# A change to a kernel

A Trainium2 kernel in raw Bass. Each change is traced through the code before it is run; then its result is given, and at the end why.

## The inputs

From the reference program:

~~~python
D_MODEL = 1024
BATCH = 1
SEQ = 512
DEPTH = 1
CHUNK = 64
Q_BLOCK = 128
HEAD_DIM = 64
N_DIFF_HEADS = 4
N_SB_HEADS = 8
DIFF_WIDTH = N_DIFF_HEADS * 2 * HEAD_DIM
SB_WIDTH = N_SB_HEADS * HEAD_DIM
MIX_WIDTH = DIFF_WIDTH + SB_WIDTH
IN_WIDTH = 3 * MIX_WIDTH
D_FF = 4 * D_MODEL
ROPE_THETA = 10000.0
NORM_EPS = 1e-6
N_MOD = 6
DEPTH_2 = 2
N_MIXERS = 2
EXPAND = 2
D_INNER = EXPAND * D_MODEL
CONV_WIDTH = 31
CONV_IN_PROJ = 3 * D_INNER
RET_HEADS = 4
RET_QK_DIM = D_MODEL // RET_HEADS
RET_V_DIM = D_INNER // RET_HEADS
RET_IN_PROJ = 2 * RET_HEADS * RET_QK_DIM + 2 * D_INNER
CHUNK_2 = 128
ROPE_BASE = 10000.0
EPS = 1e-6
N_CONV_LAYERS = (DEPTH_2 + 1) // 2
N_RET_LAYERS = DEPTH_2 // 2
_first_inputs = second_inputs
_narrow_inputs = second_inputs
M_HEADS = 8
M_DQK = 64
M_DV = 128
M_QK = M_HEADS * M_DQK
M_V = M_HEADS * M_DV
M_CONV = 4
S_HEADDIM = 64
S_INNER = D_MODEL
S_HEADS = S_INNER // S_HEADDIM
S_GROUPS = 4
S_STATE = 128
S_CONV = 4
D_FF_3 = 2752
FFN_CONV = 3
def setup_inputs(seed=0):
    out = dict(first_inputs(seed))
    for name, value in second_inputs(seed + 1).items():
        if name != "x":
            out[name + "_2"] = value
    for name, value in third_inputs(seed + 2).items():
        if name != "x":
            out[name + "_3"] = value
    return out
def setup_inputs(seed=0):
    import zlib
    import numpy as np
    out = dict(_drawn_inputs(seed))
    spreads = {}
    factors = {'mix_norm_g': 3.235, 'lambda_q1': 5.858, 'lambda_k2': 8.0, 'diff_subln_g': 4.43}
    for name, (base, spread) in spreads.items():
        noise = np.random.default_rng([zlib.crc32(name.encode()), seed]).standard_normal(out[name].shape)
        drawn = base * np.exp(spread * noise) if base else spread * noise
        out[name] = __import__('jax').numpy.asarray(drawn.astype(out[name].dtype))
    for name, factor in factors.items():
        out[name] = (out[name] * factor).astype(out[name].dtype)
    return out
~~~

## The kernel

This version passes the check below. Parts that the changes do not touch are left out, as marked.

~~~python
import math
from contextlib import ExitStack, contextmanager
import concourse.bass as bass
import numpy as np
from concourse import mybir
F32 = mybir.dt.float32
F32R = mybir.dt.float32r
I32 = mybir.dt.int32
ALU = mybir.AluOpType
ACT = mybir.ActivationFunctionType
AX_X = mybir.AxisListType.X
ds = bass.ds
P = 128
S = 512
NB = S // P
# ... lines 16 to 25 left out
M_HEADS, M_CONV = 8, 4
# ... lines 27 to 30 left out
CONST_SQ = ["ident", "ones", "rot", "diff_mask", "strict", "strict_neg", "neg_upper", "neg_ones", "causal_neg"]
def constants():
# ... lines 33 to 42 left out
    sq = {
        "ident": np.eye(P, dtype=f),
# ... lines 45 to 47 left out
        "strict": (row < col).astype(f),
# ... lines 49 to 53 left out
    squares = np.concatenate([sq[n] for n in CONST_SQ], 1)
# ... lines 55 to 80 left out
def col(st, name, c, rows=P):
# ... lines 82 to 135 left out
        before = meeting(nc, f"{name}{n}")
# ... lines 137 to 158 left out
def load_parts(nc, st, t):
# ... lines 160 to 167 left out
    moves, r, st.col0 = [], 0, {}
# ... lines 169 to 171 left out
        st.col0[name] = r
        full = n // P
        at = 0
# ... lines 175 to 220 left out
    def _(act):
# ... lines 222 to 227 left out
        for n, (name, h) in enumerate((("m_i_bias_3", M_HEADS), ("m_f_bias_3", M_HEADS),
# ... lines 229 to 235 left out
    def _(act):
        act.wait_ge(lam_done, 1)
        act.activation(st.small[:, 2:4], st.small[:, 0:2], ACT.Exp).then_inc(lam_done, 1)
# ... lines 239 to 242 left out
    def _(pe):
        pe.wait_ge(squares_in, 16)
        pe.wait_ge(x_in, 16)
        for c in range(KC):
            if c >= 4:
                pe.wait_ge(x_out, c - 3)
            for b in range(NB):
                mm = pe.transpose(st.PS[:, c % 4, b * P:(b + 1) * P], xt[:, b, c * P:(c + 1) * P], st.ident)
            mm.then_inc(xt_turned, 1)
    @columns.tensor
    def _(pe):
        pe.wait_ge(rows_in, 16 * len(moves))
        for s in range(8):
            mm = pe.transpose(st.PS[:, 4 + s // 4, (s % 4) * P:(s % 4) * P + used[s]],
                              rows[0:used[s], s, :], st.ident[0:used[s], 0:used[s]])
# ... lines 258 to 260 left out
    def _(dve):
# ... lines 262 to 264 left out
        for k, name in enumerate(("ident", "causal_neg", "strict_neg")):
            dve.tensor_copy(st.round_sq[:, k, :], st.sq[name])
# ... lines 267 to 271 left out
    def _(dve):
# ... lines 273 to 276 left out
        dve.tensor_reduce(st.small[:, 0:1], lam[:, 4, :], AX_X, ALU.add)
        dve.tensor_reduce(st.small[:, 1:2], lam[:, 5, :], AX_X, ALU.add).then_inc(lam_done, 1)
# ... lines 279 to 281 left out
        dve.tensor_scalar(st.neg_lam, st.small[:, 4:5], -LAMBDA_INIT, None, ALU.add)
        dve.tensor_scalar(st.subln, col(st, "diff_subln_g", 0), 1.0 - LAMBDA_INIT, None, ALU.mult)
    return part, columns, lam_part
def modulation_parts(nc, st, t, c_act):
# ... lines 286 to 342 left out
    def accumulate(dve, tile, even, odd):
        for k in range(KC):
# ... lines 345 to 347 left out
            else:
                dve.scalar_tensor_tensor(a, tile[:, k, :], silu_c[:, k:k + 1], a, ALU.mult, ALU.add)
# ... lines 350 to 361 left out
    def bias_and_gain(dve, a, b, norm, name):
        dve.tensor_tensor(st.mod[:, a:b], st.PS[:, 6, a:b],
                          st.params[:, st.col0["ada_b"] + a:st.col0["ada_b"] + b], ALU.add)
        dve.drain()
        g = st.params[:, st.col0[name]:st.col0[name] + KC]
        dve.scalar_tensor_tensor(st.gain[:, norm * KC:(norm + 1) * KC],
                                 st.mod[:, 24 * norm + 8:24 * norm + 16], 1.0, g, ALU.add, ALU.mult)
# ... lines 369 to 375 left out
    def _(dve):
        dve.drain()
        with dve.Fori(0, later // N) as i:
            for s in range(N):
# ... lines 380 to 383 left out
                dve.tensor_tensor(even.rearrange("p a n -> p (a n)"), even.rearrange("p a n -> p (a n)"), odd_sum, ALU.add)
# ... lines 385 to 398 left out
def norm_part(nc, st, name, src, width, eps, gain, shift=None, out=None, split=None, centre=False,
# ... lines 400 to 408 left out
    NSQ = 4
    TOTAL, SUMSQ = (st.PS[:, k, :] for k in banks)
    sq = scratch[:, 0:NSQ, :]
# ... lines 412 to 417 left out
    def _(pe):
# ... lines 419 to 425 left out
        for c in range(n):
            pe.wait_ge(squared, c + 1)
            pe.matmul(SUMSQ, st.ones, sq[:, c % NSQ, :], start=(c == 0), stop=(c == n - 1)).then_inc(added, 1)
    @part.scalar
    def _(act):
        act.drain()
        for c in range(n):
# ... lines 433 to 438 left out
            act.activation(sq[:, c % NSQ, :], src[c], ACT.Square).then_inc(squared, 1)
        act.wait_ge(added, n)
        act.activation(sq[:, 0, :], SUMSQ, ACT.Ln, bias=st.eps_col(eps), scale=1.0 / width)
        act.drain()
        act.activation(rstd, sq[:, 0, :], ACT.Exp, scale=-0.5).then_inc(rstd_in, 1)
# ... lines 444 to 462 left out
    def _(dve):
# ... lines 464 to 472 left out
        def lo(c):
            dve.wait_ge(hi_in, c + 1)
            dve.scalar_tensor_tensor(split[1][c], y[c], shift[c] if b_folded else 0.0,
                                     split[0][c].bitcast(F32), ALU.add, ALU.subtract).then_inc(lo_in, 1)
# ... lines 477 to 520 left out
        at = [q for q, ph in enumerate(self.phases) if ph.dve]
        return i * len(at) + (self.post0 + at.index(p) + 1)
    def staged_at(self, i, p):
        at = [q for q, ph in enumerate(self.phases) if ph.stages]
        return i * len(at) + (self.stage0 + at.index(p) + 1)
    def made_at(self, i, p):
        at = [q for q, ph in enumerate(self.phases) if ph.halves]
# ... lines 528 to 585 left out
        before = sum((g.base + q) % 2 == slot for q in range(p))
# ... lines 587 to 727 left out
def to_chunks(st, c0, func=ACT.Copy, scale=1.0, step=4):
# ... lines 729 to 744 left out
def add_to_x(st, gate=None, x_scale=1.0):
    def dve(e, acc, i, p):
        for b in range(2):
            x = st.X[:, ds(i * 4 + (2 * p + b), 1), :]
            a = acc[:, b:b + 1, :]
            if gate is not None:
                ins = e.scalar_tensor_tensor(x, a, gate[:, ds(i * 4 + (2 * p + b), 1)], x, ALU.mult, ALU.add)
            else:
                ins = e.scalar_tensor_tensor(x, x, x_scale, a, ALU.mult, ALU.add)
# ... lines 754 to 757 left out
def rope_part(nc, st, t):
# ... lines 759 to 766 left out
    def _(pe):
        for c in range(8):
            if c >= 4:
                pe.wait_ge(by_sin, c - 3)
            pe.matmul(st.PS[:, c % 4, :], st.sq["rot"], st.A[:, c, :], start=True, stop=True).then_inc(rotated, 1)
# ... lines 772 to 778 left out
    def _(dve):
        dve.wait_ge(tables_in, 16)
        for c in range(8):
# ... lines 782 to 785 left out
            dve.tensor_tensor(st.A[:, c, :], st.A[:, c, :], st.spare[:, 2 + c % 2, :], ALU.add).then_inc(done, 1)
            dve.drain()
    return part
def attention_part(nc, st):
    ctx = ExitStack()
    (scored, maxed, exped, weighted, turned, wt_copied, summed, squared, ss_in, rstd_in, head_out) = sems(
        nc, ctx, "diff", "scored maxed exped weighted turned wt_copied summed squared ss rstd head_out")
# ... lines 793 to 811 left out
    def _(pe):
        def scores(n):
            h, qb = divmod(n, NB)
            if n >= 1:
                pe.wait_ge(exped, n)
# ... lines 817 to 820 left out
        def turn(n):
# ... lines 822 to 827 left out
            for kb in range(qb + 1):
                mm = pe.transpose(TURNED[:, kb * P:(kb + 1) * P], E(n, 0)[:, kb * P:(kb + 1) * P], st.ident)
# ... lines 830 to 844 left out
        def logits(h):
# ... lines 846 to 848 left out
            for b in range(NB):
                mm = pe.matmul(area(Z, b), st.A[half, 16 + c, b * P:(b + 1) * P], st.A[half, 12 + c, b * P:S],
                               start=(b != 3), stop=True, skip_group_check=True)
            mm.then_inc(z_in, 1)
        def suffix_sums(h):
            pe.wait_ge(sp_in, h + 1)
            for b in range(NB):
                for i in range(b, NB):
                    pe.matmul(area(Z, b, i), st.sq["neg_upper"] if i == b else st.sq["neg_ones"],
                              area(SP, i), start=False, stop=False, skip_group_check=True)
                mm = pe.matmul(area(Z, b)[:, 0:P], st.ident_r, st.strict_neg_r,
                               start=False, stop=True, skip_group_check=True)
            mm.then_inc(suffixed, 1)
        def values(h):
# ... lines 863 to 866 left out
            for b in range(NB):
                mm = pe.matmul(S_OUT[half, b * P:S], st.A[:, 20 + b, h * 64:(h + 1) * 64], area(AW, b),
                               start=(b == 0), stop=(b == NB - 1), skip_group_check=True)
# ... lines 870 to 889 left out
    def _(act):
        def softplus(h):
# ... lines 892 to 896 left out
            act.activation(L, L, ACT.Exp, scale=-1.0)
            act.drain()
            act.activation(L, L, ACT.Ln, bias=1.0).then_inc(logged, 1)
        def attend(h):
# ... lines 901 to 903 left out
            act.activation(AW, Z, ACT.Exp).then_inc(a_in, 1)
# ... lines 905 to 907 left out
        def exps(n):
# ... lines 909 to 912 left out
            for m in range(2):
                act.activation(E(n, m)[:, 0:w], SCORES(m)[:, 0:w], ACT.Exp, bias=cols(n)[:, 2 + m:3 + m],
                               scale=scale, accum_out=cols(n)[:, 4 + m:5 + m])
            act.drain().then_inc(exped, 1)
# ... lines 917 to 925 left out
        def head_rstd(h):
# ... lines 927 to 931 left out
            act.activation(RSTD, LN, ACT.Exp, scale=-0.5).then_inc(rstd_in, 1)
# ... lines 933 to 951 left out
    def _(dve):
        def add_max(h):
# ... lines 954 to 956 left out
            dve.scalar_tensor_tensor(SP, Z, 0.0, L, ALU.max, ALU.add)
            dve.drain()
            for b in range(NB):
                ins = dve.tensor_tensor(area(SP, b)[:, 0:P], area(SP, b)[:, 0:P], st.sq["strict"], ALU.mult)
            dve.drain().then_inc(sp_in, 1)
        def maxima(n):
            dve.wait_ge(scored, n + 1)
            w = (n % NB + 1) * P
            for m in range(2):
                dve.tensor_tensor(SCORES(m)[:, w - P:w], SCORES(m)[:, w - P:w], st.sq["diff_mask"], ALU.add)
# ... lines 967 to 970 left out
        def weights(n):
            dve.wait_ge(exped, n + 1)
# ... lines 973 to 978 left out
            dve.scalar_tensor_tensor(E(n, 0)[:, 0:w], E(n, 1)[:, 0:w], cols(n)[:, 8:9], E(n, 0)[:, 0:w],
                                     ALU.mult, ALU.add).then_inc(weighted, 1)
# ... lines 981 to 994 left out
def rotary_parts(nc, st, t, memory_free, chunk_ready):
# ... lines 996 to 1011 left out
    def _(dve):
# ... lines 1013 to 1017 left out
        dve.tensor_scalar(turns, ang, 1.0 / (2.0 * math.pi), ROUND, ALU.mult, ALU.add)
        dve.drain()
        dve.tensor_scalar(turns, turns, -ROUND, None, ALU.add)
        for part in TWO_PI:
            dve.drain()
            dve.scalar_tensor_tensor(ang, turns, -part, ang, ALU.mult, ALU.add)
# ... lines 1024 to 1026 left out
    def _(dve):
# ... lines 1028 to 1030 left out
        dve.tensor_scalar(cos, cos, -2.0, 1.0, ALU.mult, ALU.add)
        dve.drain()
        for n in range(8):
# ... lines 1034 to 1041 left out
            dve.tensor_tensor(x2, R(2), R(3), ALU.add)
            dve.drain()
    return tables, sines, turn
def retention_part(nc, st, t):
# ... lines 1046 to 1049 left out
    W = lambda b: st.spare[:, 4 + b, :]
# ... lines 1051 to 1056 left out
    def _(pe):
        for h in range(RET_HEADS):
# ... lines 1059 to 1069 left out
            for e in range(4):
                for b in range(NB):
                    mm = pe.matmul(st.PS[:, 2 + e, b * P:S], st.A[:, 16 + 4 * b + h, e * P:(e + 1) * P],
                                   W(b)[:, 0:S - b * P], start=(b == 0), stop=(b == NB - 1), skip_group_check=True)
# ... lines 1074 to 1079 left out
    def _(act):
        for h in range(RET_HEADS):
# ... lines 1082 to 1089 left out
            act.activation(SQ(h)[1], SQ(h)[0], ACT.Exp, scale=-0.5).then_inc(rstd_in, 1)
    @part.vector
    def _(dve):
# ... lines 1093 to 1098 left out
        for h in range(RET_HEADS):
            for b in range(NB):
# ... lines 1101 to 1104 left out
                dve.tensor_tensor(W(b)[:, 0:S - b * P], st.PS[:, n % 2, 0:S - b * P],
# ... lines 1106 to 1110 left out
def heads_with_one(st):
    flat = st.A[:, 8:17, :].rearrange("p c n -> p (c n)")
    return flat[:, 0:NB * M_HEADS * (P + 1)].rearrange("p (b h n) -> p b h n", b=NB, h=M_HEADS)
# ... lines 1114 to 1117 left out
    return act
def gates_parts(nc, st, rows_ready):
    ctx = ExitStack()
    biased, logged, scanned, turned, m_ready, floor_in = sems(nc, ctx, "gates", "biased logged scanned turned m floor")
    hs = slice(0, M_HEADS)
    g_i, g_f, t1, t2, F, negM, floor, one = (st.A[hs, c, :] for c in range(24, 32))
    part, rest = Part(ctx), Part(ExitStack())
    @part.vector
    def _(dve):
        dve.memset(one, 1.0)
        dve.wait_ge(*rows_ready())
        dve.tensor_scalar(g_i, g_i, st.heads[hs, 0:1], None, ALU.add)
        dve.tensor_scalar(g_f, g_f, st.heads[hs, 1:2], None, ALU.add).then_inc(biased, 1)
        dve.wait_ge(logged, 1)
        dve.drain()
        dve.scalar_tensor_tensor(t2, g_f, 0.0, t1, ALU.min, ALU.subtract)
        dve.drain()
        dve.tensor_tensor_scan(F, one, t2, 0.0, ALU.mult, ALU.add)
        dve.drain()
        dve.tensor_tensor(g_i, g_i, F, ALU.subtract).then_inc(scanned, 1)
        dve.drain()
        dve.tensor_tensor_scan(t1, g_i, g_i, MASKED, ALU.max, ALU.max)
        dve.drain()
        dve.tensor_scalar(negM, t1, -1.0, None, ALU.mult)
        dve.tensor_tensor(t2, F, t1, ALU.add).then_inc(m_ready, 1)
    @rest.vector
    def _(dve):
        dve.drain()
        dve.memset(st.Bh[:, 0:2, :].bitcast(F32), 0.0)
        dve.memset(heads_with_one(st)[:, :, :, P], 1.0)
        dve.drain()
        dve.tensor_copy(st.Bh[hs, 0, :], negM)
        dve.drain()
        dve.tensor_tensor(st.Bh[hs, 1, :], negM, st.Bh[hs, 0, :].bitcast(F32), ALU.subtract)
        dve.wait_ge(turned, 1)
        dve.tensor_copy(st.cols[:, 0:16 * NB].rearrange("p (b n h) -> p n b h", b=NB, n=2),
                        st.PS[:, 6, 0:2 * NB * M_HEADS].rearrange("p (n b h) -> p n b h", n=2, b=NB))
    @part.scalar
    def _(act):
        act.wait_ge(biased, 1)
        act.activation(t1, g_f, ACT.Abs)
        act.drain()
        act.activation(t1, t1, ACT.Exp, scale=-1.0)
        act.drain()
        act.activation(t1, t1, ACT.Ln, bias=1.0).then_inc(logged, 1)
        act.wait_ge(m_ready, 1)
        act.activation(floor, t2, ACT.Exp, scale=-1.0).then_inc(floor_in, 1)
    @rest.tensor
    def _(pe):
        pe.wait_ge(scanned, 1)
        pe.wait_ge(floor_in, 1)
        for n, rows in enumerate((g_i, floor)):
            for b in range(NB):
                at = (n * NB + b) * M_HEADS
                mm = pe.transpose(st.PS[:, 6, at:at + M_HEADS], rows[:, b * P:(b + 1) * P], st.ident[hs, hs])
        mm.then_inc(turned, 1)
    return part, rest
def mlstm_part(nc, st):
    ctx = ExitStack()
    (scored, spread, exped, weighted, pv_done, kept, squared, measured, rstd_in, scaled, turned, head_out) = sems(
        nc, ctx, "ml", "scored spread exped weighted pv kept squared measured rstd scaled turned head_out")
    V = heads_with_one(st)
    W = lambda h, b: st.spare[:, 4 + 8 * (h % 2) + b, :]
    O = lambda h: st.A[:, 17 + h, :]
    negM = st.Bh[:, 0:2, :]
    SQ = lambda h, q: st.A[:, 25 + 2 * (h % 2), q * P:(q + 1) * P]
    table = lambda k: st.A[:, 26, 32 * k:32 * k + 32]
    SS, T, LN, R, FLOOR = (table(k) for k in range(5))
    at = lambda b: slice(b * P, S)
    pick = lambda h: st.ident_r[:, h:h + 1].to_broadcast([P, P])
    num = st.PS[:, 4:6, 0:2 * (P + 1)].rearrange("p c (a n) -> p c a n", a=2)
    GROUP = 4
    group = lambda a, g: a[:, NB * GROUP * g:NB * GROUP * (g + 1)]
    part = Part(ctx)
    @part.tensor
    def _(pe):
        def score(h, b):
            c, half = h // 2, slice(64 * (h % 2), 64 * (h % 2) + 64)
            n = NB * h + b
            if n >= 2:
# ... lines 1198 to 1208 stand in the diff
            pe.wait_ge(weighted, NB * (h + 1))
            for q in range(NB):
                for b in range(q + 1):
                    mm = pe.matmul(num[:, q // 2, q % 2, :], W(h, b)[:, q * P:(q + 1) * P], V[:, b, h, :],
                                   start=(b == 0), stop=(b == q))
            mm.then_inc(pv_done, 1)
        def turn(h):
            pe.wait_ge(scaled, h + 1)
            if h >= 2:
                pe.wait_ge(head_out, h - 1)
# ... lines 1219 to 1227 stand in the diff
                    turn(b - 1)
        values(M_HEADS - 1)
        for h in range(GROUP - 1, M_HEADS):
            turn(h)
    @part.scalar
    def _(act):
        def squares(h):
            act.wait_ge(kept, h + 1)
            if h >= 2:
                act.wait_ge(squared, h - 1)
            for q in range(NB):
                ins = act.activation(SQ(h, q), O(h)[:, q * P:(q + 1) * P], ACT.Square,
                                     accum_out=SS[:, NB * h + q:NB * h + q + 1])
            ins.then_inc(squared, 1)
        def rstd(g):
            act.wait_ge(measured, g + 1)
            act.activation(group(LN, g), group(LN, g), ACT.Ln)
            act.drain()
            act.activation(group(R, g), group(LN, g), ACT.Exp, scale=-0.5).then_inc(rstd_in, 1)
        def out(h):
            act.wait_ge(turned, h + 1)
            act.activation(O(h), st.PS[:, 6 + h % 2, :], ACT.Copy,
# ... lines 1250 to 1259 stand in the diff
                if h == M_HEADS - 1 and b >= 2:
                    out(b - 2)
            if h:
                squares(h - 1)
        squares(M_HEADS - 1)
        rstd(1)
        for h in range(2, M_HEADS):
            out(h)
    @part.vector
    def _(dve):
        def keep(h):
            dve.wait_ge(pv_done, h + 1)
            dve.tensor_copy(O(h).rearrange("p (c a n) -> p c a n", c=2, a=2), num[:, :, :, 0:P])
            cols = slice(NB * h, NB * h + NB)
            dve.tensor_scalar(T[:, cols].rearrange("p (c a) -> p c a", c=2), num[:, :, :, P], 1e-3, None, ALU.mult)
            dve.drain().then_inc(kept, 1)
        def measure(g):
            dve.wait_ge(squared, GROUP * (g + 1))
            dve.tensor_tensor(group(T, g), group(T, g), group(T, g), ALU.mult)
            dve.drain()
            dve.tensor_tensor(group(T, g), group(T, g), group(FLOOR, g), ALU.max)
            dve.drain()
            dve.scalar_tensor_tensor(group(LN, g), group(SS, g), 1.0 / P, group(T, g),
                                     ALU.mult, ALU.add).then_inc(measured, 1)
        def scale(h):
            dve.wait_ge(rstd_in, h // GROUP + 1)
            for q in range(NB):
                o = O(h)[:, q * P:(q + 1) * P]
                ins = dve.tensor_scalar(o, o, R[:, NB * h + q:NB * h + q + 1], None, ALU.mult)
            ins.then_inc(scaled, 1)
        floors = st.cols[:, 0:16 * NB].rearrange("p (b n) -> p n b", b=NB)[:, M_HEADS:2 * M_HEADS, :]
        dve.tensor_scalar(FLOOR.rearrange("p (h b) -> p h b", b=NB), floors, 1e12, 1e-3, ALU.min, ALU.mult)
# ... lines 1292 to 1302 stand in the diff
                    keep(h - 1)
                    if h == GROUP + 1:
                        measure(0)
                if h == GROUP + 2:
                    scale(b)
        keep(M_HEADS - 1)
        measure(1)
        for h in range(GROUP, M_HEADS):
            scale(h)
    return part
CUMSUM_AT = [(1, 0), (2, 0), (3, 0), (2, 3 * P)]
def steps_parts(nc, st, rows_ready):
    ctx = ExitStack()
    biased, logged, rate_in, dt_in, summed, turned, free = sems(nc, ctx, "steps", "biased logged rate dt summed turned free")
    hs = slice(0, S_HEADS)
    y, t1, one, dt, a = (st.A[hs, c, :] for c in range(5))
    part, rest = Part(ctx), Part(ExitStack())
    @part.vector
    def _(dve):
        dve.drain().then_inc(free, 1)
        dve.memset(st.Bl[:, 1:8, :].bitcast(F32), 0.0)
        dve.wait_ge(*rows_ready())
        dve.memset(one, 1.0)
        dve.tensor_scalar(y, y, st.heads[hs, 2:3], None, ALU.add).then_inc(biased, 1)
        dve.wait_ge(logged, 1)
        dve.drain()
        dve.scalar_tensor_tensor(dt, y, 0.0, t1, ALU.max, ALU.add).then_inc(dt_in, 1)
        dve.wait_ge(rate_in, 1)
        dve.drain()
        dve.tensor_scalar(a, dt, st.heads[hs, 4:5], -1.0, ALU.mult, ALU.mult)
        dve.drain()
        for b, (c, at) in enumerate(CUMSUM_AT):
            n = S - b * P
            dve.tensor_tensor_scan(st.spare[hs, c, at:at + n], one[:, 0:n], a[:, b * P:S], 0.0, ALU.mult, ALU.add)
        dve.drain().then_inc(summed, 1)
        for b, (c, at) in enumerate(CUMSUM_AT):
            n = S - b * P
            dve.tensor_copy(st.Bl[hs, c, at:at + n], st.spare[hs, c, at:at + n])
        dve.drain()
        for b, (c, at) in enumerate(CUMSUM_AT):
            n = S - b * P
            dve.tensor_tensor(st.Bl[hs, c + 4, at:at + n], st.spare[hs, c, at:at + n],
                              st.Bl[hs, c, at:at + n].bitcast(F32), ALU.subtract)
    @rest.vector
    def _(dve):
        dve.wait_ge(turned, 1)
        dve.tensor_scalar(st.cols[:, 0:64], st.PS[:, 6, 0:64], -1.0, None, ALU.mult)
        dve.tensor_copy(st.cols[:, 64:128], st.PS[:, 7, 0:64])
    @part.scalar
    def _(act):
        act.wait_ge(free, 1)
        act.activation(st.heads[hs, 4:5], st.heads[hs, 3:4], ACT.Exp).then_inc(rate_in, 1)
        act.wait_ge(biased, 1)
        act.activation(t1, y, ACT.Abs)
        act.drain()
        act.activation(t1, t1, ACT.Exp, scale=-1.0)
        act.drain()
        act.activation(t1, t1, ACT.Ln, bias=1.0).then_inc(logged, 1)
    @rest.tensor
    def _(pe):
        pe.wait_ge(dt_in, 1)
        pe.wait_ge(summed, 1)
        for b, (c, at) in enumerate(CUMSUM_AT):
            pe.transpose(st.PS[:, 6, 16 * b:16 * b + 16], st.spare[hs, c, at:at + P], st.ident[hs, hs])
            mm = pe.transpose(st.PS[:, 7, 16 * b:16 * b + 16], dt[:, b * P:(b + 1) * P], st.ident[hs, hs])
        mm.then_inc(turned, 1)
    return part, rest
def mamba_inputs_part(nc, st):
    ctx = ExitStack()
    turned, scaled = sems(nc, ctx, "mx", "turned scaled")
    XT = st.A[:, 0:8, :].rearrange("p (b c) n -> p b (c n)", b=NB)
    part = Part(ctx)
    @part.tensor
    def _(pe):
        for c in range(8):
            if c >= 4:
                pe.wait_ge(scaled, c - 3)
            for b in range(NB):
                mm = pe.transpose(st.PS[:, c % 4, b * P:(b + 1) * P], st.A[:, 16 + c, b * P:(b + 1) * P], st.ident)
            mm.then_inc(turned, 1)
    @part.vector
    def _(dve):
        for c in range(8):
            dve.wait_ge(turned, c + 1)
            for b in range(NB):
                for r in range(2):
# ... lines 1389 to 1394 left out
def mamba_part(nc, st):
    ctx = ExitStack()
    cb_in, spread, exped, weighted, pv_done, pair_out = sems(nc, ctx, "mb", "cb spread exped weighted pv pair_out")
    XT = st.A[:, 0:8, :].rearrange("p (b c) n -> p b (c n)", b=NB)
    W = lambda h, b: st.spare[:, 4 * (h % 2) + b, :]
    at = lambda b: slice(b * P, S)
    R = S_HEADS // S_GROUPS
    pick = lambda h: st.ident_r[:, h:h + 1].to_broadcast([P, P])
    part = Part(ctx)
    @part.tensor
    def _(pe):
        def spread_sums(h, b):
            n = NB * h + b
            if n >= 2:
                pe.wait_ge(exped, n - 1)
            k, c0 = CUMSUM_AT[b]
            for half_of in range(2):
                pe.matmul(st.PS[:, 4 + n % 2, at(b)], pick(h),
                          st.Bl[:, k + 4 * half_of, c0:c0 + S - b * P],
                          start=(half_of == 0), stop=False, skip_group_check=True)
            pe.matmul(st.PS[:, 4 + n % 2, b * P:(b + 1) * P], st.ident_r, st.causal_neg_r,
                      start=False, stop=True, skip_group_check=True).then_inc(spread, 1)
        def values(h):
# ... lines 1418 to 1420 left out
            for b in range(NB):
                pe.wait_ge(weighted, NB * h + b + 1)
                mm = pe.matmul(st.PS[half, 6 + c % 2, at(b)], XT[:, b, h * 64:(h + 1) * 64], W(h, b)[:, at(b)],
                               start=(b == 0), stop=(b == NB - 1), skip_group_check=True)
# ... lines 1425 to 1442 left out
    def _(act):
        for h in range(S_HEADS):
            for b in range(NB):
                n = NB * h + b
                act.wait_ge(spread, n + 1)
                if h >= 2:
                    act.wait_ge(pv_done, h - 1)
                act.activation(W(h, b)[:, at(b)], st.PS[:, 4 + n % 2, at(b)], ACT.Exp,
                               bias=st.cols[:, 16 * b + h:16 * b + h + 1]).then_inc(exped, 1)
    @part.vector
    def _(dve):
        for h in range(S_HEADS):
            for b in range(NB):
                n = NB * h + b
                dve.wait_ge(cb_in, NB * (h // R) + b + 1)
                dve.wait_ge(exped, n + 1)
                dve.tensor_tensor(W(h, b)[:, at(b)], W(h, b)[:, at(b)], st.PS[:, b, at(b)],
                                  ALU.mult).then_inc(weighted, 1)
            for c in [h // 2 - 1] if h and h % 2 == 0 else [h // 2] if h == S_HEADS - 1 else []:
                dve.wait_ge(pv_done, 2 * c + 2)
                dve.scalar_tensor_tensor(st.A[:, 16 + c, :], st.A[:, 16 + c, :], st.skip[:, c:c + 1],
                                         st.PS[:, 6 + c % 2, :], ALU.mult, ALU.add).then_inc(pair_out, 1)
    return part
def group_norm_part(nc, st, src, gain, hi, lo, src_ready):
# ... lines 1467 to 1478 left out
    def _(act):
# ... lines 1480 to 1486 left out
        for g in range(S_GROUPS):
            act.activation(SQ(2 * g), SQ(2 * g), ACT.Exp, scale=-0.5).then_inc(rstd_in, 1)
# ... lines 1489 to 1502 left out
def store_part(nc, st, out):
# ... lines 1504 to 1508 left out
    def _(pe):
        for b in range(NB):
            for c in range(KC):
                mm = pe.transpose(st.PS[:, 2 * b + c // 4, (c % 4) * P:(c % 4 + 1) * P],
                                  st.X[:, c, b * P:(b + 1) * P], st.ident)
# ... lines 1514 to 1533 left out
def short_conv(st, e, out, acc, taps, weight, rows):
    for back in range(taps):
        for b, m in enumerate(rows):
# ... lines 1537 to 1539 left out
            else:
                ins = e.scalar_tensor_tensor(out[0:m, b, back:S], acc[0:m, b, 0:S - back], w,
                                             out[0:m, b, back:S], ALU.mult, ALU.add)
# ... lines 1543 to 1545 left out
def param(st, name, c, m=P):
    return st.params[0:m, ds(c + st.col0[name], 1)]
def conv_tiles(st, w, rhs, n, col0, dst, name, bias, taps, first=0):
# ... lines 1549 to 1557 left out
def conv_module_steps(nc, st, w, rhs):
# ... lines 1559 to 1603 left out
    def add_products(e, i, p):
# ... lines 1605 to 1608 left out
        for half in (p % 3,) if not isinstance(i, int) or i < 4 else (0, 1):
# ... lines 1610 to 1612 left out
            for k in range(1, BESIDE // 2) if half == 0 else range(BESIDE // 2, BESIDE):
                ins = e.tensor_tensor(pool_sum, pool_sum, PROD[k], ALU.add)
# ... lines 1615 to 1619 left out
    def conv(e, i, p):
        h = p // 3
        for k in range(BESIDE + 2, CONV_K):
            for b in range(2):
# ... lines 1624 to 1626 left out
                e.scalar_tensor_tensor(s, U[:, b, k:k + S], wts[:, k, b:b + 1], s, ALU.mult, ALU.add)
# ... lines 1628 to 1631 left out
        e.tensor_tensor(halfway, sums[:, 0:2, :], pool_sum, ALU.add)
        e.drain()
        e.tensor_tensor(st.A[:, ds(i * 4 + 2 * h, 2), :], halfway, sums[:, 2:4, :], ALU.add).then_inc(summed, 2)
# ... lines 1635 to 1648 left out
def gated_ffn_steps(nc, st, t, H, B, first_ready):
# ... lines 1650 to 1652 left out
    def pair(g, j0, rounds, width, ready):
# ... lines 1654 to 1665 left out
        def product(e, acc, i, p):
# ... lines 1667 to 1670 left out
            for b, m in enumerate(rows):
                e.scalar_tensor_tensor(at(val, b, m), at(val, b, m), param(st, "fvb", chunk(i, b), m),
                                       at(gate, b, m), ALU.add, ALU.mult)
# ... lines 1674 to 1698 left out
def program(nc, t, out, stop=None):
    ctx = ExitStack()
    st = Store()
# ... lines 1702 to 1705 left out
    with ctx:
        base = -(-nc.sbuf_base // 32) * 32
        st.Bh, st.Bl = sb("Bh", [P, KC, S], F32R), sb("Bl", [P, KC, S], F32R)
        st.spare = nc.alloc_sbuf_tensor_at("spare", [P, 2 * KC, S], F32, offset=base)
        assert nc.sbuf_base >= base + 2 * KC * S * 4
        st.X = sb("X", [P, KC, S])
        st.A = sb("A", [P, 32, S])
        st.raw = sb("raw", [P, 8, S])
        st.Wh, st.Wl = sb("Wh", [P, SLOTS, KC, TW], F32R), sb("Wl", [P, SLOTS, KC, TW], F32R)
        st.Hh, st.Hl = sb("Hh", [P, KC, S], F32R), sb("Hl", [P, KC, S], F32R)
        st.params = sb("params", [P, 8 * P])
        st.squares = sb("squares", [P, len(CONST_SQ), P])
        st.round_sq = sb("round_sq", [P, 3, P], F32R)
        st.ident_r, st.causal_neg_r, st.strict_neg_r = (st.round_sq[:, k, :] for k in range(3))
        st.small = sb("small", [P, 16])
        st.cols = sb("cols", [P, 128])
        mod = sb("mod", [P, 64])
        st.heads = sb("heads", [16, 8])
        st.skip = sb("skip", [P, 8])
        st.inv_freq = sb("inv_freq", [P, 1])
        misc = sb("misc", [P, 8])
        st.extra = sb("extra", [P, 2, S])
        st.PS = ctx.enter_context(nc.psum_tensor("PS", [P, 8, S], F32))
        st.mod, st.gain = mod[:, 0:48], mod[:, 48:64]
        st.neg_lam, st.subln = misc[:, 0:1], misc[:, 1:2]
        st.eps = {1e-6: misc[:, 2:3], 1e-5: misc[:, 3:4]}
        st.eps_col = lambda e: st.eps[e]
        st.sq = {n: st.squares[:, k, :] for k, n in enumerate(CONST_SQ)}
        st.ident, st.ones = st.sq["ident"], st.sq["ones"]
        st.raw_slot = lambda s: st.raw[:, 4 * s:4 * s + 4, :].rearrange("p c (h n) -> p (c h) n", h=2)
        st.stage = st.A[:, 28:32, :].rearrange("p (s b) n -> p s b n", s=2)
        A = lambda a, n: chunks(st.A, a, n)
        X = chunks(st.X, 0, KC)
        H, B = (st.Hh, st.Hl), (st.Bh, st.Bl)
# ... lines 1740 to 1745 left out
        def first_steps():
# ... lines 1747 to 1753 left out
            sq = tiles(w_in, H, 2, 1536, act=to_chunks(st, 12, scale=0.125))
            for n, seg in enumerate((dq_dk, dv, sq)):
                seg.beside_load = lambda sp, i, p, n=n: load_later(sp, i + n + (n > 0), p)
            return (load, mod_products, columns, mod_rest), [
                norm1, mod_later, dq_dk, dv, sq,
# ... lines 1759 to 1801 left out
        at_z = at_i + 2 * M_HEADS
# ... lines 1803 to 1810 left out
        def third_steps():
# ... lines 1812 to 1836 left out
            i_rows, f_rows = (
                tiles(w3, H, 1, at_i + n * M_HEADS, width=M_HEADS, act=rows_to(24 + n, M_HEADS), order="gate",
# ... lines 1839 to 1863 left out
        def fifth_steps():
# ... lines 1865 to 1867 left out
            def merge(e, s, acc, i, p):
                e.tensor_tensor(s, acc, st.A[:, ds(i * 4 + 2 * p, 2), :], ALU.mult)
                e.drain()
                return e.tensor_tensor(s, s, st.A[:, ds(i * 4 + (8 + 2 * p), 2), :], ALU.add)
# ... lines 1872 to 1885 left out
        at = next(n for n, s in enumerate(steps) if isinstance(s, Part) and "sync" in s.programs) + 2
# ... lines 1887 to 1905 left out
~~~

## The check

Each version is built for the chip and then run in the instruction-level simulator with its race detector on. The run must end, and the outputs must be finite and agree with the reference within bounds. A version can fail by a data race, a semaphore race, a deadlock, NaN or inf, wrong values, a read of memory that it has not written, or a refusal by the build. The simulator fills memory that was never written with NaN and refuses most reads of bytes that still belong to an earlier tile.

## Change 1, to the kernel above

~~~diff
--- before.py
+++ after.py
@@ -1198,11 +1198,13 @@
                 pe.wait_ge(weighted, n - 1)
             pe.matmul(st.PS[:, n % 2, at(b)], st.A[half, 4 + c, b * P:(b + 1) * P],
                       st.A[half, c, at(b)], start=True, stop=True).then_inc(scored, 1)
+        def spread_floor(h):
+            if h >= 2:
+                pe.wait_ge(exped, NB * (h - 1))
             for half_of in range(2):
-                pe.matmul(st.PS[:, 2 + n % 2, at(b)], pick(h), negM[:, half_of, at(b)], start=(half_of == 0),
-                          stop=False, skip_group_check=True)
-            pe.matmul(st.PS[:, 2 + n % 2, b * P:(b + 1) * P], st.ident_r, st.causal_neg_r,
-                      start=False, stop=True, skip_group_check=True).then_inc(spread, 1)
+                mm = pe.matmul(st.PS[:, 2 + h % 2, :], pick(h), negM[:, half_of, :], start=(half_of == 0),
+                               stop=(half_of == 1))
+            mm.then_inc(spread, 1)
         def values(h):
             if h:
                 pe.wait_ge(kept, h)
@@ -1219,9 +1221,12 @@
             for q in range(NB):
                 mm = pe.transpose(st.PS[:, 6 + h % 2, q * P:(q + 1) * P], O(h)[:, q * P:(q + 1) * P], st.ident)
             mm.then_inc(turned, 1)
+        spread_floor(0)
         for h in range(M_HEADS):
             for b in range(NB):
                 score(h, b)
+                if b == 0 and h + 1 < M_HEADS:
+                    spread_floor(h + 1)
                 if b == 1 and h:
                     values(h - 1)
                 if h == M_HEADS - 1 and b:
@@ -1250,10 +1255,10 @@
                            scale=col(st, "m_norm_g_3", h)).then_inc(head_out, 1)
         for h in range(M_HEADS):
             for b in range(NB):
-                act.wait_ge(spread, NB * h + b + 1)
+                act.wait_ge(spread, h + 1)
                 if h >= 2:
                     act.wait_ge(pv_done, h - 1)
-                act.activation(W(h, b)[:, at(b)], st.PS[:, 2 + (NB * h + b) % 2, at(b)], ACT.Exp,
+                act.activation(W(h, b)[:, at(b)], st.PS[:, 2 + h % 2, at(b)], ACT.Exp,
                                bias=st.cols[:, 16 * b + h:16 * b + h + 1]).then_inc(exped, 1)
                 if h == GROUP + 1 and b == 1:
                     rstd(0)
@@ -1292,11 +1297,21 @@
         dve.drain()
         dve.tensor_tensor(FLOOR, FLOOR, FLOOR, ALU.mult)
         dve.drain()
+        causal = st.A[:, 28, 0:P]
+        dve.tensor_tensor(causal, st.sq["strict"], st.ident, ALU.add)
+        dve.drain()
+        def cut(h, b):
+            dve.wait_ge(exped, NB * h + b + 1)
+            w = W(h, b)[:, b * P:(b + 1) * P]
+            dve.scalar_tensor_tensor(w, w, 1.0, causal, ALU.min, ALU.mult)
         for h in range(M_HEADS):
+            cut(h, 0)
             for b in range(NB):
                 n = NB * h + b
+                if b + 1 < NB:
+                    cut(h, b + 1)
+                dve.drain()
                 dve.wait_ge(scored, n + 1)
-                dve.wait_ge(exped, n + 1)
                 dve.scalar_tensor_tensor(W(h, b)[:, at(b)], st.PS[:, n % 2, at(b)], 0.125, W(h, b)[:, at(b)],
                                          ALU.mult, ALU.mult).then_inc(weighted, 1)
                 if b == 1 and h:
~~~

### Trace

1. The hunks in order, with GROUP = 4, NB = 4, M_HEADS = 8, n = 4h+b.
 - PE `score`: keeps the score matmul into bank n%2. It loses the two -M matmuls and the `causal_neg_r` matmul into bank 2+n%2.
 - PE `spread_floor(h)`: new. Two matmuls over all 512 columns of bank 2+h%2, with one `spread` increment per head instead of one per block.
 - PE loop: `spread_floor(0)` comes first, then `spread_floor(h + 1)` after `score(h, 0)`.
 - ACT loop: waits `spread` at h+1 and reads bank 2+h%2.
 - DVE: new `causal` in `st.A[:, 28, 0:P]`. New `cut(h, b)` waits `exped` and rewrites the diagonal 128x128 square of W(h, b). The calls are `cut(h, 0)` before each head's blocks, then `cut(h, b + 1)` ahead of each block's weighting, with a drain. The old `exped` wait in the block loop is gone.

2. Does reuse of banks 2 and 3 stay ordered? `spread_floor(2)` overwrites bank 2, which ACT read for head 0 (n = 0..3). It waits `pe.wait_ge(exped, NB * (h - 1))` = 4, so all four reads have completed. Middle trip: `spread_floor(5)` overwrites bank 3, last read by head 3 (n = 12..15), and waits for 16. Last trip: `spread_floor(7)` waits for 24, and head 5 ends at n = 23. Each value is exact. Heads 0 and 1 need no wait, each being its bank's first use in this part.

3. Are the matmuls legal and properly started? The output is 512 fp32, one whole 2 KiB bank. `start=(half_of == 0)` clears the bank's bits, and the second matmul accumulates. The operands are `pick(h)` and `negM[:, half_of, :]`, the same float32r buffers as before at full width. In the `rest` part of gates, Bh chunks 0 and 1 are set to zero over all 128 partitions, then filled for 8 rows, so every column read has been written.

4. Score banks 0 and 1: `pe.wait_ge(weighted, n - 1)` means that weighting n-2 has finished before score n overwrites its bank. For n = 2 that is `weighted` >= 1. The wide DVE instruction still reads bank n%2 after `scored` >= n+1. This reuse is ordered.

5. Is the mask right? W has keys on partitions and queries on columns. `strict` is row < col, and adding `ident` gives key <= query. Unmasked squares may hold large exponentials, even inf. `ALU.min` with 1.0 brings them to 1 and the product with 0 gives 0. On the causal side the exponent is a value minus its running maximum, so it is about 0 at most and the clamp costs only rounding. Values are sound by design. Whether an intermediate inf is reached depends on gate values that are not printed.

6. Chunk 28 of A: V takes 8 to 16, O takes 17 to 24, SQ takes 25 and 27, the tables take 26, and scores read 0 to 7. Gates used row 28 as F on 8 partitions, all on DVE. `st.stage` also spans 28 to 31, and its users are left out. The passing mlstm part reads `st.cols` and Bh, written by DVE in `rest`, with no semaphore of its own, which points to a meeting between parts. Nothing printed shows an access to chunk 28 during mlstm.

7. Same-engine order on DVE: the Trainium skill says that back-to-back Vector instructions do not make a read-after-write safe without a wait. `causal` is followed by `dve.drain()`. `cut(h, b)` is followed by at least one `dve.drain()` before the weighting of block b. The weighted W goes to PE only through `weighted`, incremented after both writes.

8. Does the look-ahead wait fit ACT's order? Head 0: `cut(0, 0)` needs `exped` 1, and in b = 0 `cut(0, 1)` needs 2. ACT needs only `spread` 1 for all four, so it advances freely. Head 2: ACT waits `pv_done` 1, from `values(0)`, issued in head 1 at b = 1. Its weights belong to head 0, so it arrives. PE's `spread_floor(3)` in head 2 waits `exped` 8, head 1's last exponential, which also arrives.

9. Head 5 (GROUP + 1) has ACT work inside the block loop: `if h == GROUP + 1 and b == 1: rstd(0)`. ACT issues exp(5,0), making `exped` 21, then exp(5,1), making 22. It then enters `rstd(0)`, where `act.wait_ge(measured, g + 1)` asks for `measured` >= 1. Exp(5,2), the 23rd increment, comes only after that on ACT's queue.

10. Who raises `measured`? Only `measure(g)`, and `measure(0)` sits under `if b == 1 and h:` after `keep(h - 1)`, when h == GROUP + 1. DVE in head 5: `cut(5, 0)` waits 21, met. b = 0: `cut(5, 1)` waits 22, met, and weighting 20 proceeds. b = 1: `if b + 1 < NB: cut(h, b + 1)` runs `cut(5, 2)` first, whose `dve.wait_ge(exped, NB * h + b + 1)` = 20+2+1 = 23. DVE stops there, before weighting 21, `keep(4)` and `measure(0)`.

11. Is there another way out? `exped` is incremented only by ACT's exponentials, one per block. ACT's 23rd stands behind `rstd(0)`, and `measured` stands behind DVE's wait for 23. ACT and DVE programs are in order, so the cycle closes whatever the timing. The earlier code waited `exped` 22 at block (5,1), which ACT had already given, and then reached `measure(0)`. The look-ahead of one block is what crosses ACT's stop point.

12. Other mid-loop ACT stops: in head 7, `out(b - 2)` waits `turned`, which relies on the scaling done in head 6 and the PE turns. It lies beyond the stop in head 5 and does not alter it. `squares(4)` comes after head 5 on ACT and is never reached.

13. Ranking: bank reuse, masking and drains close in the printed lines. The use of chunk 28 by unseen stages and an intermediate inf are only possibilities. The cycle in head 5 is certain on every schedule: ACT holds at `measured` >= 1 with `exped` at 22, and DVE holds at `exped` >= 23 with `measured` at 0. PE then stalls on `weighted`. The forecast is a deadlock.

Verdict before the run: it deadlocks (chance of passing: 2 in 100).

### Result

The version deadlocked.

~~~text
DeadlockException: Deadlock detected!
simulate(): machine quiescent with 23 timeline(s) still parked — deadlock:
  Core 0: DVE waits for ACT, ACT waits for DVE.
  The program has branches, so an instruction said to be still to come may never run.
  Core 0: DVE is stuck at I-14978 (TensorScalarPtr, kernel.py:1306): ml_exped (Sem111) is 22 and must be >= 23. ACT I-13978 (Activation, kernel.py:1261) would add 1, but comes 5 instructions after I-13973, where ACT is stuck; 9 more instructions would add to it.
  Core 0: ACT is stuck at I-13973 (Activation, kernel.py:1249): ml_measured (Sem106) is 0 and must be >= 1. DVE I-14991 (TensorScalarPtr, kernel.py:1287) would add 1, but co
~~~

## Trying a fix

Steps 9 and 10 found it: ml_exped 22 against DVE's 23 is `cut(5, 2)`; ml_measured 0 against ACT's 1 is `rstd(0)`. The second half is cut short. ACT must issue the 23rd exponential before stopping; moving `rstd(0)` to b == 2 supplies it and keeps the look-ahead.

~~~diff
--- before.py
+++ after.py
@@ -1261,5 +1261,5 @@
                 act.activation(W(h, b)[:, at(b)], st.PS[:, 2 + h % 2, at(b)], ACT.Exp,
                                bias=st.cols[:, 16 * b + h:16 * b + h + 1]).then_inc(exped, 1)
-                if h == GROUP + 1 and b == 1:
+                if h == GROUP + 1 and b == 2:
                     rstd(0)
                 if h == M_HEADS - 1 and b >= 2:
~~~

ACT now reaches `exped` 23 before waiting for `measured`, so DVE passes `cut(5, 2)`, weights block 21 and runs `keep(4)` and `measure(0)`. The wait for 24 follows those calls. In head 7, `out(0)` needs `turned` 1, which requires no weighting from that head, so it should not close another cycle. Risks are a hidden use of chunk 28 and the values of the new mask, neither of which the deadlocked run reached the end to test. Chance of passing: 88 in 100.

The patched version passed the check.

The pass confirms that the cycle in head 5 is gone and that no second fault shows on these inputs; the patched version was not run on a chip. The patch cures the fault: it changes the order on ACT and adds no wait. The look-ahead of `cut` and the shared -M banks stay. It gives up only the earlier place of `rstd(0)`, now one exponential later. ACT is not the only side that could move: calling `cut(5, 2)` on DVE after `measure(0)` would also break this cycle, since weighting 21 needs only `exped` 22. That variant was not run.

## Why change 1 failed

Each engine runs its program in order, so a set of waits cannot be met when each increment stands behind the other engine's wait. That rule comes from the code and the message. Before the change, block (5,1) asked for no exponential beyond the ones ACT had given before `rstd(0)`. A chip would be harmed too: the Trainium skill on debugging hangs names unsatisfiable semaphore waits as a cause. The chip run itself is not run.

The trace in hindsight. The forecast was right, by the real cause. Steps 9 to 11 decided it. The simulator pass of the patched version leaves bank reuse (step 2), masking (step 5) and chunk 28 (step 6) unobjected to on the test's inputs; it shows nothing about the chip. Step 6 rested on left-out lines for `st.stage` and inferred a meeting between parts. Step 5 left open an intermediate inf, raised only as a possibility; the patched version keeps the same `cut`, and its outputs were finite.

To carry over. When a wait in a loop is moved one iteration ahead, recount at each iteration where the producing engine stops mid-loop for something the waiting engine issues later. The special-case iterations, here `h == GROUP + 1 and b == 1`, need the count first.
